# Initial count of one for the back-pressure semaphores of the select, spread and expert phases, with their waits moved to match

A Trainium2 kernel in raw Bass, reviewed for correctness before it was run.

## The reference

~~~python
import math
import jax, jax.numpy as jnp
from jax import lax
import numpy as np
D_MODEL = 1024
BATCH = 1
SEQ = 1024
DEPTH = 1
MEM_LEN = 256
C_CONV = D_MODEL
CONV_WIDTH = 31
SB_HEADS = 16
SB_HEAD_DIM = D_MODEL // SB_HEADS
D_ATT = SB_HEADS * SB_HEAD_DIM
N_BRANCHES = 2
D_IN = 2 * C_CONV + 3 * D_ATT + N_BRANCHES * D_MODEL
Q_BLOCK = 128
XA_HEADS = 4
XA_HEAD_DIM = D_MODEL // XA_HEADS
PEER_HEADS = 8
PEER_KEYS = 128
PEER_EXPERTS = PEER_KEYS * PEER_KEYS
PEER_QDIM = 256
PEER_HALF = PEER_QDIM // 2
PEER_TOPK = 16
TOK_BLOCK = 128
EPS = 1e-6
kernel_name = "hybrid_conv_stickbreak_peer_block"
def rms_norm(x, g):
    xf = x.astype(jnp.float32)
    xf = xf * lax.rsqrt(jnp.mean(xf * xf, axis=-1, keepdims=True) + EPS)
    return (xf * g.astype(jnp.float32)).astype(x.dtype)
def layer_norm(x, g, b):
    xf = x.astype(jnp.float32)
    mu = jnp.mean(xf, axis=-1, keepdims=True)
    var = jnp.mean(jnp.square(xf - mu), axis=-1, keepdims=True)
    y = (xf - mu) * lax.rsqrt(var + EPS)
    return (y * g.astype(jnp.float32) + b.astype(jnp.float32)).astype(x.dtype)
def conformer_conv(glu_in, dw_w, dw_b, ln_g, ln_b, w_proj):
    a, gt = jnp.split(glu_in, 2, axis=-1)
    u = a * jax.nn.sigmoid(gt)
    y = lax.conv_general_dilated(
        u, dw_w[:, None, :], window_strides=(1,),
        padding=[(CONV_WIDTH - 1, 0)],
        dimension_numbers=('NWC', 'WIO', 'NWC'),
        feature_group_count=C_CONV) + dw_b
    y = jax.nn.silu(layer_norm(y, ln_g, ln_b))
    return y @ w_proj
def stick_breaking_attention(q, k, v):
    b, s, h, dh = q.shape
    n_blk = s // Q_BLOCK
    kt = k.transpose(0, 2, 1, 3)
    vt = v.transpose(0, 2, 1, 3)
    qb = q.reshape(b, n_blk, Q_BLOCK, h, dh).transpose(1, 0, 3, 2, 4)
    starts = jnp.arange(n_blk, dtype=jnp.int32) * Q_BLOCK
    key_pos = jnp.arange(s, dtype=jnp.int32)
    scale = 1.0 / math.sqrt(dh)
    def block(args):
        q_blk, t0 = args
        z = jnp.einsum('bhqd,bhkd->bhqk', q_blk, kt).astype(jnp.float32) * scale
        q_pos = t0 + jnp.arange(Q_BLOCK, dtype=jnp.int32)
        causal = key_pos[None, :] < q_pos[:, None]
        log_1m = jnp.where(causal, -jax.nn.softplus(z), 0.0)
        after = lax.cumsum(log_1m, axis=3, reverse=True) - log_1m
        w = jnp.where(causal, jnp.exp(jax.nn.log_sigmoid(z) + after), 0.0)
        return jnp.einsum('bhqk,bhkd->bhqd', w.astype(vt.dtype), vt)
    o = lax.map(block, (qb, starts))
    return o.transpose(1, 0, 3, 2, 4).reshape(b, s, h * dh)
def memory_cross_attention(h, m, w_xq, w_xkv, w_xo):
    b, s, _ = h.shape
    m_len = m.shape[1]
    q = (h @ w_xq).reshape(b, s, XA_HEADS, XA_HEAD_DIM)
    kv = (m @ w_xkv).reshape(b, m_len, 2, XA_HEADS, XA_HEAD_DIM)
    k, v = kv[:, :, 0], kv[:, :, 1]
    sc = jnp.einsum('bshd,bmhd->bhsm', q, k).astype(jnp.float32) / math.sqrt(XA_HEAD_DIM)
    p = jax.nn.softmax(sc, axis=-1).astype(v.dtype)
    o = jnp.einsum('bhsm,bmhd->bshd', p, v).reshape(b, s, D_MODEL)
    return o @ w_xo
def peer_ffn(h, w_pq, sub_keys, u_emb, v_emb):
    b, s, d = h.shape
    q = (h @ w_pq).reshape(b, s, PEER_HEADS, 2, PEER_HALF)
    sc = jnp.einsum('bshpc,pnc->bshpn', q, sub_keys).astype(jnp.float32)
    top_v, top_i = lax.top_k(sc, PEER_TOPK)
    cand = (top_v[..., 0, :, None] + top_v[..., 1, None, :]).reshape(
        b, s, PEER_HEADS, PEER_TOPK * PEER_TOPK)
    best_v, best_i = lax.top_k(cand, PEER_TOPK)
    i1 = jnp.take_along_axis(top_i[..., 0, :], best_i // PEER_TOPK, axis=-1)
    i2 = jnp.take_along_axis(top_i[..., 1, :], best_i % PEER_TOPK, axis=-1)
    expert = i1 * PEER_KEYS + i2
    gate = jax.nn.softmax(best_v, axis=-1)
    n_blk = s // TOK_BLOCK
    def to_blocks(a):
        return a.reshape(b, n_blk, TOK_BLOCK, *a.shape[2:]).swapaxes(0, 1)
    def block(args):
        h_blk, e_blk, g_blk = args
        u = u_emb[e_blk]
        a = jnp.einsum('bthkd,btd->bthk', u, h_blk).astype(jnp.float32)
        act = (jax.nn.gelu(a) * g_blk).astype(h_blk.dtype)
        return jnp.einsum('bthk,bthkd->btd', act, v_emb[e_blk])
    out = lax.map(block, (to_blocks(h), to_blocks(expert), to_blocks(gate)))
    return out.swapaxes(0, 1).reshape(b, s, d)
def setup_inputs(seed: int = 0) -> dict:
    key = jax.random.key(seed)
    ks = jax.random.split(key, 26)
    def nrm(k, shape, scale):
        return jax.random.normal(k, shape, jnp.float32) * scale
    def gain(k, shape):
        return 1.0 + 0.01 * jax.random.normal(k, shape, jnp.float32)
    L = DEPTH
    return {
        "x": nrm(ks[0], (BATCH, SEQ, D_MODEL), 1.0),
        "mem": nrm(ks[1], (BATCH, MEM_LEN, D_MODEL), 1.0),
        "norm_mix_g": gain(ks[2], (L, D_MODEL)),
        "w_in": nrm(ks[3], (L, D_MODEL, D_IN), D_MODEL ** -0.5),
        "b_gate": nrm(ks[4], (L, N_BRANCHES * D_MODEL), 0.1),
        "conv_dw_w": nrm(ks[5], (L, CONV_WIDTH, C_CONV), CONV_WIDTH ** -0.5),
        "conv_dw_b": nrm(ks[6], (L, C_CONV), 0.02),
        "conv_ln_g": gain(ks[7], (L, C_CONV)),
        "conv_ln_b": nrm(ks[8], (L, C_CONV), 0.02),
        "w_conv_out": nrm(ks[9], (L, C_CONV, D_MODEL), C_CONV ** -0.5),
        "w_attn_out": nrm(ks[10], (L, D_ATT, D_MODEL), D_ATT ** -0.5),
        "w_out": nrm(ks[11], (L, D_MODEL, D_MODEL), D_MODEL ** -0.5),
        "norm_xattn_g": gain(ks[12], (L, D_MODEL)),
        "norm_mem_g": gain(ks[13], (L, D_MODEL)),
        "w_xq": nrm(ks[14], (L, D_MODEL, D_MODEL), D_MODEL ** -0.5),
        "w_xkv": nrm(ks[15], (L, D_MODEL, 2 * D_MODEL), D_MODEL ** -0.5),
        "w_xo": nrm(ks[16], (L, D_MODEL, D_MODEL), D_MODEL ** -0.5),
        "norm_ffn_g": gain(ks[17], (L, D_MODEL)),
        "w_peer_q": nrm(ks[18], (L, D_MODEL, PEER_HEADS * PEER_QDIM), D_MODEL ** -0.5),
        "peer_sub_keys": nrm(ks[19], (L, 2, PEER_KEYS, PEER_HALF), PEER_HALF ** -0.5),
        "peer_u": nrm(ks[20], (L, PEER_EXPERTS, D_MODEL), D_MODEL ** -0.5),
        "peer_v": nrm(ks[21], (L, PEER_EXPERTS, D_MODEL), PEER_HEADS ** -0.5),
        "norm_final_g": gain(ks[22], (D_MODEL,)),
    }
def reference(x, mem, norm_mix_g, w_in, b_gate, conv_dw_w, conv_dw_b, conv_ln_g, conv_ln_b,
              w_conv_out, w_attn_out, w_out, norm_xattn_g, norm_mem_g, w_xq, w_xkv, w_xo,
              norm_ffn_g, w_peer_q, peer_sub_keys, peer_u, peer_v, norm_final_g):
    b, s, _ = x.shape
    splits = [2 * C_CONV, 2 * C_CONV + D_ATT, 2 * C_CONV + 2 * D_ATT, 2 * C_CONV + 3 * D_ATT]
    for l in range(DEPTH):
        h = rms_norm(x, norm_mix_g[l])
        proj = h @ w_in[l]
        conv_in, q, k, v, gate_logits = jnp.split(proj, splits, axis=-1)
        gates = jax.nn.sigmoid(gate_logits + b_gate[l])
        g_conv, g_attn = jnp.split(gates, 2, axis=-1)
        conv_out = conformer_conv(conv_in, conv_dw_w[l], conv_dw_b[l],
                                  conv_ln_g[l], conv_ln_b[l], w_conv_out[l])
        attn = stick_breaking_attention(q.reshape(b, s, SB_HEADS, SB_HEAD_DIM),
                                        k.reshape(b, s, SB_HEADS, SB_HEAD_DIM),
                                        v.reshape(b, s, SB_HEADS, SB_HEAD_DIM))
        attn_out = attn @ w_attn_out[l]
        x = x + (g_conv * conv_out + g_attn * attn_out) @ w_out[l]
        h = rms_norm(x, norm_xattn_g[l])
        m = rms_norm(mem, norm_mem_g[l])
        x = x + memory_cross_attention(h, m, w_xq[l], w_xkv[l], w_xo[l])
        h = rms_norm(x, norm_ffn_g[l])
        x = x + peer_ffn(h, w_peer_q[l], peer_sub_keys[l], peer_u[l], peer_v[l])
    return rms_norm(x, norm_final_g)
_drawn_inputs = setup_inputs
def setup_inputs(seed=0):
    import zlib
    import numpy as np
    out = dict(_drawn_inputs(seed))
    spreads = {}
    factors = {'norm_mix_g': 4.025,
     'conv_ln_g': 5.307,
     'conv_ln_b': 3.843,
     'norm_xattn_g': 8.0,
     'norm_mem_g': 8.0,
     'norm_ffn_g': 26.352,
     'norm_final_g': 31.792}
    for name, (base, spread) in spreads.items():
        noise = np.random.default_rng([zlib.crc32(name.encode()), seed]).standard_normal(out[name].shape)
        drawn = base * np.exp(spread * noise) if base else spread * noise
        out[name] = __import__('jax').numpy.asarray(drawn.astype(out[name].dtype))
    for name, factor in factors.items():
        out[name] = (out[name] * factor).astype(out[name].dtype)
    return out
~~~

## The kernel before

This version passed the check below.

Parts that the change does not touch are left out, as marked.

~~~python
from contextlib import ExitStack
import numpy as np
import concourse.bass as bass
from concourse import mybir
P = 128
D = 1024
T = 1024
M = 256
NC = D // P
NT = T // P
H = 512
TAPS = 31
PAD = TAPS - 1
SB_HD = 64
XH = 4
PH = 8
KEYS = 128
TOPK = 16
EPS = 1e-6
LOWEST = -3.4028235e38
F32 = mybir.dt.float32
F32R = mybir.dt.float32r
U32 = mybir.dt.uint32
ALU = mybir.AluOpType
ACT = mybir.ActivationFunctionType
AX = mybir.AxisListType
ds = bass.ds
class Phase:
# ... lines 29 to 32 left out
    def sb(self, name, shape, dt=F32):
        return self.tensors.enter_context(self.nc.sbuf_tensor(f"{self.tag}_{name}", shape, dt))
    def ps(self, name, shape):
        return self.tensors.enter_context(self.nc.psum_tensor(f"{self.tag}_{name}", shape, F32))
    def sem(self, name, start=0):
        self.sems.append(self.nc.alloc_semaphore(name=f"{self.tag}_{name}"))
# ... lines 39 to 74 left out
def mixer_phase(nc, xT, gain, wstream, conv_w, h_out, y_out, attn_out):
    with Phase(nc, "mix") as m:
        NW = 5
        NG = 2 * NW
# ... lines 79 to 140 left out
        NCELL = len(cells)
        col0 = [max(0, kb - 4 * qh) * P for qh, kb in cells]
        masked = [kb >= 4 * qh for qh, kb in cells]
        NMASK = sum(masked)
# ... lines 145 to 414 left out
def merge_phase(nc, xT, h_in, y_in, attn_in, wstream, ln_g, ln_b, gate_b, x_out):
    with Phase(nc, "merge") as m:
        NW = 4
# ... lines 418 to 435 left out
        c_loaded = m.sem("c_loaded")
        ones_made = m.sem("ones_made")
        mean_sum = m.sem("mean_sum")
        mean_made = m.sem("mean_made")
# ... lines 440 to 484 left out
        def _(pool):
            nc.gpsimd.memset(ones[:], 1.0).then_inc(ones_made, 1)
        @block.tensor
        def _(pe):
            pe.wait_ge(ones_made, 1)
            for k in range(NC):
                if k % 4 == 0:
# ... lines 492 to 594 left out
def cross_attention_phase(nc, x_in, gain, memT, mem_gain, wstream, x_out):
    with Phase(nc, "xattn") as m:
        NW = 6
        HC = 2
        MT = M // P
# ... lines 600 to 650 left out
        GH = 2 * NW
        GROUPS = [("q", 0, 0), ("q", 0, 1), ("q", 1, 0), ("q", 1, 1), ("k", 0, 0), ("k", 1, 0), ("v", 0, 0), ("v", 1, 0)]
        NGR = len(GROUPS)
# ... lines 654 to 847 left out
def select_phase(nc, x_in, gain, keysT, wstream, h_out, sel_out):
    with Phase(nc, "select") as m:
        K = TOPK
# ... lines 851 to 859 left out
        sc = m.sb("sc", [P, 2, NT, KEYS])
        sc2 = m.sb("sc2", [P, 2, NT, KEYS])
        top = m.sb("top", [P, 2, NT, K])
        idx = m.sb("idx", [P, 2, NT, K], U32)
        idxf = m.sb("idxf", [P, 2, NT, K])
        cand = m.sb("cand", [P, NT, K * K])
        cand2 = m.sb("cand2", [P, NT, K * K])
        best = m.sb("best", [P, NT, K])
        bidx = m.sb("bidx", [P, NT, K], U32)
        part = m.sb("part", [P, 2, NT, K], U32)
        partf = m.sb("partf", [P, 2, NT, K])
        iota16 = m.sb("iota16", [P, K])
        hit = m.sb("hit", [P, NT, K, K])
        shifted = m.sb("shifted", [P, NT, K])
        expv = m.sb("expv", [P, NT, K])
        total, inv = m.sb("total", [P, NT]), m.sb("inv", [P, NT])
        res = m.sb("res", [P, 3, NT, PH, K])
        resT = m.sb("resT", [P, 3, T])
        gemm = m.ps("gemm", [P, 2, H])
        scps = m.ps("scps", [P, 2, NT, KEYS])
        turned = m.ps("turned", [P, 2, H])
        x_loaded = [m.sem(f"x_loaded{i}") for i in range(2)]
        c_loaded = m.sem("c_loaded")
        made = m.sem("made")
        sq_made, sq_used, h_made = m.sem("sq_made"), m.sem("sq_used"), m.sem("h_made")
        w_loaded = [m.sem(f"w_loaded{c}") for c in range(2)]
        w_used = m.sem("w_used")
        group_done = m.sem("group_done")
        evicted = [m.sem(f"evicted{b}") for b in range(2)]
        scored = m.sem("scored")
        sc_made = m.sem("sc_made")
        first8, index8, cut8, last8, index16 = [m.sem(n) for n in ("first8", "index8", "cut8", "last8", "index16")]
        idxf_made = m.sem("idxf_made")
        cand_made = m.sem("cand_made")
        cfirst8, cindex8, ccut8, clast8, cindex16 = [m.sem(n) for n in ("cfirst8", "cindex8", "ccut8", "clast8", "cindex16")]
        part_made, partf_made = m.sem("part_made"), m.sem("partf_made")
        hit_step = m.sem("hit_step")
        shift_made, exp_made, gate_step = m.sem("shift_made"), m.sem("exp_made"), m.sem("gate_step")
        res_made = m.sem("res_made")
        turn_done, turn_read = m.sem("turn_done"), m.sem("turn_read")
        held = m.sem("held")
        h_stored, stored = m.sem("h_stored"), m.sem("stored")
        block = m.block()
        @block.sync
        def _(sync):
            for i in range(2):
                sync.dma_start(xT[:, 4 * i:4 * i + 4], x_in[:, 4 * i:4 * i + 4]).then_inc(x_loaded[i], 16)
            sync.dma_start(g_sb[:], gain).then_inc(c_loaded, 16)
            sync.dma_start(keys[:], keysT).then_inc(c_loaded, 16)
            for c in range(2):
                sync.dma_start(w_sb[:, c], wstream[c]).then_inc(w_loaded[c], 16)
            sync.wait_ge(h_made, NC)
            sync.dma_start(h_out, hT[:]).then_inc(h_stored, 16)
            with sync.Fori(0, PH - 1) as hd:
                for c in range(2):
                    sync.wait_ge(w_used, hd * 2 + (c + 1))
                    sync.dma_start(w_sb[:, c], wstream[ds(hd * 2 + (2 + c), 1)].rearrange("a p c n -> (a p) c n")
                                   ).then_inc(w_loaded[c], 16)
            sync.wait_ge(turn_read, 6)
            sync.dma_start(sel_out, resT[:]).then_inc(stored, 16)
            sync.wait_ge(h_stored, 16)
            sync.wait_ge(stored, 16)
        @block.gpsimd
        def _(pool):
            nc.gpsimd.memset(ones[:], 1.0).then_inc(made, 1)
            nc.gpsimd.iota(iota16[:], pattern=[[1, K]], base=0, channel_multiplier=0,
                           allow_small_or_imprecise_dtypes=True).then_inc(made, 1)
            pool.wait_ge(made, 2)
            nc.gpsimd.affine_select(out=ident[:], in_=ones[:], pattern=[[-1, P]], compare_op=ALU.is_equal, fill=0.0,
                                    base=0, channel_multiplier=1).then_inc(made, 1)
        @block.tensor
        def _(pe):
            pe.wait_ge(made, 3)
            for k in range(NC):
                pe.wait_ge(sq_made, k + 1)
                for h in range(2):
                    mm = nc.tensor.matmul(gemm[:, h], ones[:], sq[:, k % 2, h * H:h * H + H], start=(k == 0), stop=(k == NC - 1))
                mm.then_inc(sq_used, 1)
            pe.wait_ge(h_made, NC)
            pe.wait_ge(c_loaded, 32)
            with pe.Fori(0, PH) as hd:
                for c in range(2):
                    pe.wait_ge(w_loaded[c], hd * 16 + 16)
                    for h in range(2):
                        pe.wait_ge(evicted[h], hd * 2 + (c + 1))
                        for k in range(NC):
                            mm = nc.tensor.matmul(gemm[:, h], w_sb[:, c, k], hT[:, k, h * H:h * H + H],
                                                  start=(k == 0), stop=(k == NC - 1))
                        mm.then_inc(group_done, 1)
                    pe.wait_ge(group_done, hd * 4 + (2 * c + 2))
                    pe.sem_inc(w_used, 1)
                for c in range(2):
                    pe.wait_ge(evicted[1], hd * 2 + (c + 2))
                    pe.wait_ge(evicted[0], hd * 2 + (c + 2))
                    pe.wait_ge(sc_made, hd * 2)
                    for t in range(NT):
                        mm = nc.tensor.matmul(scps[:, c, t], qT[:, c, t * P:t * P + P], keys[:, c], start=True, stop=True)
                    mm.then_inc(scored, 1)
            pe.wait_ge(res_made, 3 * PH)
            for g in range(6):
                r, b = g // 2, g % 2
                if g >= 2:
                    pe.wait_ge(turn_read, g - 1)
                for x in range(4):
                    mm = nc.tensor.transpose(turned[:, b, x * P:x * P + P],
                                             res[:, r, 4 * (g % 2) + x].rearrange("p h k -> p (h k)"), ident[:])
                mm.then_inc(turn_done, 1)
        @block.scalar
        def _(act):
            for k in range(NC):
                act.wait_ge(x_loaded[k // 4], 16)
                if k >= 2:
                    act.wait_ge(sq_used, k - 1)
                nc.scalar.activation(sq[:, k % 2], xT[:, k], ACT.Square).then_inc(sq_made, 1)
            norm.root(nc, act)
            nc.scalar.preload_act_table(ACT.Exp)
            with act.Fori(0, PH) as hd:
                for c in range(2):
                    for h in range(2):
                        act.wait_ge(group_done, hd * 4 + (2 * c + h + 1))
                        act.wait_ge(scored, hd * 2)
                        nc.scalar.activation(qT[:, c, h * H:h * H + H], gemm[:, h], ACT.Copy).then_inc(evicted[h], 1)
                for c in range(2):
                    act.wait_ge(scored, hd * 2 + (c + 1))
                    act.wait_ge(index16, hd * 16)
                    nc.scalar.activation(sc[:, c], scps[:, c], ACT.Copy).then_inc(sc_made, 1)
                act.wait_ge(shift_made, hd + 1)
                nc.scalar.activation(expv[:], shifted[:], ACT.Exp).then_inc(exp_made, 1)
            for g in range(6):
                act.wait_ge(turn_done, g + 1)
                nc.scalar.activation(resT[:, g // 2, (g % 2) * H:(g % 2) * H + H], turned[:, g % 2], ACT.Copy).then_inc(turn_read, 1)
        def alone(dve, sem, value):
            dve.wait_ge(sem, value)
            dve.sem_inc(held, 1)
        @block.vector
        def _(dve):
            dve.wait_ge(sq_used, NC)
            norm.start(nc, dve, [(slice(h * H, h * H + H), gemm[:, h]) for h in range(2)], lambda h: evicted[h])
            norm.finish(nc, dve)
            dve.wait_ge(norm.made, 1)
            dve.wait_ge(c_loaded, 32)
            for k in range(NC):
                nc.vector.scalar_tensor_tensor(out=hT[:, k], in0=xT[:, k], scalar=g_sb[:, k:k + 1], in1=norm.rstd[:],
                                               op0=ALU.mult, op1=ALU.mult).then_inc(h_made, 1)
            units = [(c, t) for c in range(2) for t in range(NT)]
            NU = len(units)
            with dve.Fori(0, PH) as hd:
                alone(dve, sc_made, hd * 2 + 2)
                for c, t in units:
                    nc.vector.max(top[:, c, t, 0:8], sc[:, c, t]).then_inc(first8, 1)
                alone(dve, first8, hd * NU + NU)
                for c, t in units:
                    nc.vector.max_index(idx[:, c, t, 0:8], top[:, c, t, 0:8], sc[:, c, t]).then_inc(index8, 1)
                    nc.vector.match_replace(sc2[:, c, t], top[:, c, t, 0:8], sc[:, c, t], LOWEST).then_inc(cut8, 1)
                alone(dve, cut8, hd * NU + NU)
                for c, t in units:
                    nc.vector.max(top[:, c, t, 8:16], sc2[:, c, t]).then_inc(last8, 1)
                alone(dve, last8, hd * NU + NU)
                for c, t in units:
                    nc.vector.max_index(idx[:, c, t, 8:16], top[:, c, t, 8:16], sc2[:, c, t]).then_inc(index16, 1)
                for t in range(NT):
                    nc.vector.tensor_tensor(cand[:, t].rearrange("p (a b) -> p a b", b=K),
                                            top[:, 0, t].unsqueeze(2).to_broadcast([P, K, K]),
                                            top[:, 1, t].unsqueeze(1).to_broadcast([P, K, K]), ALU.add).then_inc(cand_made, 1)
                dve.wait_ge(index8, hd * NU + NU)
                dve.wait_ge(index16, hd * NU + NU)
                nc.vector.tensor_copy(idxf[:], idx[:]).then_inc(idxf_made, 1)
                alone(dve, cand_made, hd * NT + NT)
                for t in range(NT):
                    nc.vector.max(best[:, t, 0:8], cand[:, t]).then_inc(cfirst8, 1)
                alone(dve, cfirst8, hd * NT + NT)
                for t in range(NT):
                    nc.vector.max_index(bidx[:, t, 0:8], best[:, t, 0:8], cand[:, t]).then_inc(cindex8, 1)
                    nc.vector.match_replace(cand2[:, t], best[:, t, 0:8], cand[:, t], LOWEST).then_inc(ccut8, 1)
                alone(dve, ccut8, hd * NT + NT)
                for t in range(NT):
                    nc.vector.max(best[:, t, 8:16], cand2[:, t]).then_inc(clast8, 1)
                alone(dve, clast8, hd * NT + NT)
                for t in range(NT):
                    nc.vector.max_index(bidx[:, t, 8:16], best[:, t, 8:16], cand2[:, t]).then_inc(cindex16, 1)
                nc.vector.tensor_tensor(shifted[:], best[:], best[:, :, 0:1].to_broadcast([P, NT, K]), ALU.subtract
                                        ).then_inc(shift_made, 1)
                dve.wait_ge(cindex8, hd * NT + NT)
                dve.wait_ge(cindex16, hd * NT + NT)
                nc.vector.tensor_single_scalar(part[:, 0], bidx[:], 4, ALU.logical_shift_right).then_inc(part_made, 1)
                nc.vector.tensor_single_scalar(part[:, 1], bidx[:], K - 1, ALU.bitwise_and).then_inc(part_made, 1)
                dve.wait_ge(part_made, hd * 2 + 2)
                nc.vector.tensor_copy(partf[:], part[:]).then_inc(partf_made, 1)
                dve.wait_ge(partf_made, hd + 1)
                dve.wait_ge(idxf_made, hd + 1)
                for c in range(2):
                    if c == 0:
                        dve.wait_ge(made, 3)
                    dve.wait_ge(res_made, hd * 3 + c)
                    nc.vector.tensor_tensor(hit[:], partf[:, c].unsqueeze(3).to_broadcast([P, NT, K, K]),
                                            iota16[:].unsqueeze(1).unsqueeze(1).to_broadcast([P, NT, K, K]), ALU.is_equal
                                            ).then_inc(hit_step, 1)
                    dve.wait_ge(hit_step, hd * 4 + (2 * c + 1))
                    nc.vector.tensor_tensor(hit[:], hit[:], idxf[:, c].unsqueeze(2).to_broadcast([P, NT, K, K]), ALU.mult
                                            ).then_inc(hit_step, 1)
                    dve.wait_ge(hit_step, hd * 4 + (2 * c + 2))
                    nc.vector.tensor_reduce(res[:, c, :, ds(hd, 1), :].rearrange("p t a k -> p t (a k)"), hit[:], AX.X, ALU.add
                                            ).then_inc(res_made, 1)
                dve.wait_ge(exp_made, hd + 1)
                nc.vector.tensor_reduce(total[:], expv[:], AX.X, ALU.add).then_inc(gate_step, 1)
                dve.wait_ge(gate_step, hd * 2 + 1)
                nc.vector.reciprocal(inv[:], total[:]).then_inc(gate_step, 1)
                dve.wait_ge(gate_step, hd * 2 + 2)
                nc.vector.tensor_tensor(res[:, 2, :, ds(hd, 1), :].rearrange("p t a k -> p t (a k)"), expv[:],
                                        inv[:].unsqueeze(2).to_broadcast([P, NT, K]), ALU.mult).then_inc(res_made, 1)
def spread_phase(nc, sel_in, g_out):
    with Phase(nc, "spread") as m:
        B = 16
        S = 8
        NS = B // S
        sel = m.sb("sel", [P, 3, T])
        now = m.sb("now", [P, 3, B])
        iota = m.sb("iota", [P, KEYS])
        one1 = m.sb("one1", [P, NS, S, KEYS])
        one2 = m.sb("one2", [P, NS, S, KEYS])
        stage = m.sb("stage", [P, 2, KEYS, P])
        ps = m.ps("g", [P, NS, 2, 4, KEYS])
        loaded = m.sem("loaded")
        iota_made = m.sem("iota_made")
        now_made = m.sem("now_made")
        ones_made = m.sem("ones_made")
        g_done = m.sem("g_done")
        staged = m.sem("staged")
        stored = [m.sem(f"stored{b}") for b in range(2)]
        block = m.block()
        STEPS = P // B
        def tiles(eng, body):
            with eng.Fori(0, NT // 2) as tt:
                for par in range(2):
                    with eng.Fori(0, STEPS) as st:
                        body(tt, par, st)
        def steps(tt, par, st):
            return tt * (2 * STEPS) + (st + par * STEPS)
        @block.sync
        def _(sync):
            sync.dma_start(sel[:], sel_in).then_inc(loaded, 16)
            with sync.Fori(0, NT // 2) as tt:
                for par in range(2):
                    sync.wait_ge(staged, tt * (2 * STEPS * 4) + (par + 1) * STEPS * 4)
                    sync.dma_start(g_out.rearrange("a p t -> p a t")[:, :, ds(tt * (2 * P) + par * P, P)],
                                   stage[:, par]).then_inc(stored[par], 16)
            for b in range(2):
                sync.wait_ge(stored[b], 16 * (NT // 2))
        @block.gpsimd
        def _(pool):
            nc.gpsimd.iota(iota[:], pattern=[[1, KEYS]], base=0, channel_multiplier=0,
                           allow_small_or_imprecise_dtypes=True).then_inc(iota_made, 1)
        @block.vector
        def _(dve):
            dve.wait_ge(loaded, 16)
            dve.wait_ge(iota_made, 1)
            def body(tt, par, st):
                n = steps(tt, par, st)
                dve.wait_ge(ones_made, n * NS)
                nc.vector.tensor_copy(now[:], sel[:, :, ds(n * B, B)]).then_inc(now_made, 1)
                dve.wait_ge(now_made, n + 1)
                for s in range(NS):
                    dve.wait_ge(g_done, n * (2 * NS))
                    for x in range(S):
                        t = s * S + x
                        nc.vector.tensor_scalar(one1[:, s, x], iota[:], now[:, 0, t:t + 1], None, ALU.is_equal)
                        last = nc.vector.tensor_scalar(one2[:, s, x], iota[:], now[:, 1, t:t + 1], now[:, 2, t:t + 1],
                                                       ALU.is_equal, ALU.mult)
                    last.then_inc(ones_made, 1)
            tiles(dve, body)
        @block.tensor
        def _(pe):
            def body(tt, par, st):
                n = steps(tt, par, st)
                for s in range(NS):
                    pe.wait_ge(ones_made, n * NS + (s + 1))
                    for b in range(2):
                        pe.wait_ge(staged, n * (2 * NS))
                        for x in range(4):
                            mm = nc.tensor.matmul(ps[:, s, b, x], one1[:, s, 4 * b + x], one2[:, s, 4 * b + x],
                                                  start=True, stop=True)
                        mm.then_inc(g_done, 1)
            tiles(pe, body)
        @block.scalar
        def _(act):
            def body(tt, par, st):
                n = steps(tt, par, st)
                act.wait_ge(stored[par], tt * 16)
                for s in range(NS):
                    for b in range(2):
                        act.wait_ge(g_done, n * (2 * NS) + (2 * s + b + 1))
                        nc.scalar.activation(stage[:, par, :, ds(st * B + (s * S + 4 * b), 4)],
                                             ps[:, s, b].rearrange("p t i -> p i t"), ACT.Copy).then_inc(staged, 1)
            tiles(act, body)
def expert_phase(nc, h_in, x_in, g_in, u_stream, v_stream, final_gain, out):
    with Phase(nc, "expert") as m:
        E = 2
        NG = KEYS // E
        NQ = 4
        QC = NC // NQ
        QG = 2 * QC
        SG = NQ * QG
        hhi = m.sb("hhi", [P, NC, T], F32R)
        hlo = m.sb("hlo", [P, NC, T], F32R)
        acc = m.sb("acc", [P, NC, T])
        g_sb = m.sb("gain", [P, NC])
        ones = m.sb("ones", [P, P])
        uraw = m.sb("uraw", [P, E, NC, P])
        uhi = m.sb("uhi", [P, E, NC, P], F32R)
        ulo = m.sb("ulo", [P, E, NC, P], F32R)
        vraw = m.sb("vraw", [P, NQ, E, QC * P])
        vhi = m.sb("vhi", [P, NQ, E, QC * P], F32R)
        vlo = m.sb("vlo", [P, NQ, E, QC * P], F32R)
        graw = m.sb("graw", [P, E, T])
        act = m.sb("act", [P, E, T])
        ahi = m.sb("ahi", [P, 2, E, T], F32R)
        alo = m.sb("alo", [P, 2, E, T], F32R)
        aps = m.ps("a", [P, E, 2, H])
        ops = m.ps("o", [P, QC, 2, H])
        h_loaded = [m.sem(f"h_loaded{b}") for b in range(2)]
        x_loaded, c_loaded = m.sem("x_loaded"), m.sem("c_loaded")
        ones_made = m.sem("ones_made")
        hhi_made, hlo_made = m.sem("hhi_made"), m.sem("hlo_made")
        u_loaded = [m.sem(f"u_loaded{e}") for e in range(E)]
        g_loaded = [m.sem(f"g_loaded{e}") for e in range(E)]
        v_loaded = [m.sem(f"v_loaded{q}") for q in range(NQ)]
        uhi_made, ulo_made = m.sem("uhi_made"), m.sem("ulo_made")
        vhi_made, vlo_made = m.sem("vhi_made"), m.sem("vlo_made")
        a_done = m.sem("a_done")
        gelu_made = m.sem("gelu_made")
        gated = m.sem("gated")
        ahi_made, alo_made = m.sem("ahi_made"), m.sem("alo_made")
        o_done = m.sem("o_done")
        added = m.sem("added")
        sq_made, sq_used, sum_read = m.sem("sq_made"), m.sem("sq_used"), [m.sem(f"sum_read{h}") for h in range(2)]
        step, rooted = m.sem("step"), m.sem("rooted")
        y_made, stored = m.sem("y_made"), m.sem("stored")
        block = m.block()
        def groups(eng, body):
            with eng.Fori(0, NG // 2 - 1) as gg:
                for par in range(2):
                    body(gg * 2 + par, par, False)
            for par in range(2):
                body(NG - 2 + par, par, par == 1)
        @block.sync
        def _(sync):
            for k in range(NC):
                if k >= 2:
                    sync.wait_ge(hhi_made, k - 1)
                    sync.wait_ge(hlo_made, k - 1)
                sync.dma_start(act[:, k % 2], h_in[:, k]).then_inc(h_loaded[k % 2], 16)
                if k == 1:
                    for e in range(E):
                        sync.dma_start(uraw[:, e], u_stream[e]).then_inc(u_loaded[e], 16)
            for e in range(E):
                sync.dma_start(graw[:, e], g_in[e]).then_inc(g_loaded[e], 16)
            for q in range(NQ):
                sync.dma_start(vraw[:, q], v_stream[0, q]).then_inc(v_loaded[q], 16)
            sync.dma_start(acc[:], x_in).then_inc(x_loaded, 16)
            sync.dma_start(g_sb[:], final_gain).then_inc(c_loaded, 16)
            with sync.Fori(0, NG - 1) as g:
                for e in range(E):
# ... lines 1222 to 1234 left out
            for k in range(NC):
                sync.wait_ge(y_made, k + 1)
                sync.dma_start(out[:, k], acc[:, k]).then_inc(stored, 16)
            sync.wait_ge(stored, 16 * NC)
        def split_low(eng, low, raw, high):
            return eng.tensor_tensor(low, raw, high.bitcast(F32), ALU.subtract)
        @block.gpsimd
        def _(pool):
            nc.gpsimd.memset(ones[:], 1.0).then_inc(ones_made, 1)
            for e in range(E):
                pool.wait_ge(uhi_made, e + 1)
                split_low(nc.gpsimd, ulo[:, e], uraw[:, e], uhi[:, e]).then_inc(ulo_made, 1)
            def body(g, par, last):
                if not last:
                    for e in range(E):
                        pool.wait_ge(uhi_made, g * E + (E + e + 1))
                        split_low(nc.gpsimd, ulo[:, e], uraw[:, e], uhi[:, e]).then_inc(ulo_made, 1)
                for q in range(NQ):
                    pool.wait_ge(vhi_made, g * NQ + (q + 1))
                    split_low(nc.gpsimd, vlo[:, q], vraw[:, q], vhi[:, q]).then_inc(vlo_made, 1)
            groups(pool, body)
        @block.scalar
        def _(act_eng):
            for e in range(E):
                act_eng.wait_ge(u_loaded[e], 16)
                nc.scalar.activation(uhi[:, e], uraw[:, e], ACT.Copy).then_inc(uhi_made, 1)
            for k in range(NC):
                act_eng.wait_ge(h_loaded[k % 2], 16 * (k // 2 + 1))
                nc.scalar.activation(hhi[:, k], act[:, k % 2], ACT.Copy).then_inc(hhi_made, 1)
            act_eng.wait_ge(hlo_made, NC)
            nc.scalar.preload_act_table(ACT.Gelu_apprx_tanh)
            def body(g, par, last):
                for e in range(E):
                    for h in range(2):
                        act_eng.wait_ge(a_done, g * (2 * E) + (2 * e + h + 1))
                        act_eng.wait_ge(alo_made, g * E)
                        nc.scalar.activation(act[:, e, h * H:h * H + H], aps[:, e, h], ACT.Gelu_apprx_tanh
                                             ).then_inc(gelu_made, 1)
                    if not last:
                        act_eng.wait_ge(u_loaded[e], g * 16 + 32)
                        act_eng.wait_ge(ulo_made, g * E + (e + 1))
                        nc.scalar.activation(uhi[:, e], uraw[:, e], ACT.Copy).then_inc(uhi_made, 1)
                    act_eng.wait_ge(gated, g * E + (e + 1))
                    act_eng.wait_ge(o_done, g * SG)
                    nc.scalar.activation(ahi[:, par, e], act[:, e], ACT.Copy).then_inc(ahi_made, 1)
                for q in range(NQ):
                    act_eng.wait_ge(v_loaded[q], g * 16 + 16)
                    act_eng.wait_ge(o_done, g * SG + (q + 1) * QG)
                    nc.scalar.activation(vhi[:, q], vraw[:, q], ACT.Copy).then_inc(vhi_made, 1)
            groups(act_eng, body)
            for k in range(NC):
                act_eng.wait_ge(added, QG + NG * SG)
                if k >= 2:
                    act_eng.wait_ge(sq_used, k - 1)
                nc.scalar.activation(act[:, k % 2], acc[:, k], ACT.Square).then_inc(sq_made, 1)
            act_eng.wait_ge(step, 1)
            nc.scalar.activation(graw[:, 1], act[:, 1], ACT.Sqrt).then_inc(rooted, 1)
        @block.vector
        def _(dve):
            for k in range(NC):
                dve.wait_ge(hhi_made, k + 1)
                split_low(nc.vector, hlo[:, k], act[:, k % 2], hhi[:, k]).then_inc(hlo_made, 1)
            dve.wait_ge(x_loaded, 16)
            def body(g, par, last):
                for e in range(E):
                    dve.wait_ge(gelu_made, g * (2 * E) + (2 * e + 2))
                    dve.wait_ge(g_loaded[e], g * 16 + 16)
                    nc.vector.tensor_tensor(act[:, e], act[:, e], graw[:, e], ALU.mult).then_inc(gated, 1)
                    dve.wait_ge(ahi_made, g * E + (e + 1))
                    split_low(nc.vector, alo[:, par, e], act[:, e], ahi[:, par, e]).then_inc(alo_made, 1)
                for w in range(SG):
                    q, d, h = w // QG, w // 2 % QC, w % 2
                    k = q * QC + d
                    dve.wait_ge(o_done, g * SG + (SG + w + 1))
                    nc.vector.tensor_tensor(acc[:, k, h * H:h * H + H], acc[:, k, h * H:h * H + H], ops[:, d, h], ALU.add
                                            ).then_inc(added, 1)
            groups(dve, body)
            dve.wait_ge(sq_used, NC)
            mean, inv, rstd = graw[:, 0], act[:, 1], graw[:, 1]
            for h in range(2):
                nc.vector.tensor_scalar(mean[:, h * H:h * H + H], aps[:, 0, h], 1.0 / D, EPS, ALU.mult, ALU.add
                                        ).then_inc(sum_read[h], 1)
                dve.wait_ge(sum_read[h], 1)
            nc.vector.reciprocal(inv, mean).then_inc(step, 1)
            dve.wait_ge(rooted, 1)
            nc.vector.tensor_tensor(inv, mean, rstd, ALU.mult).then_inc(step, 1)
            dve.wait_ge(step, 2)
            nc.vector.tensor_tensor(inv, inv, rstd, ALU.mult).then_inc(step, 1)
            dve.wait_ge(step, 3)
            nc.vector.tensor_scalar(inv, inv, -0.5, 1.5, ALU.mult, ALU.add).then_inc(step, 1)
            dve.wait_ge(step, 4)
            nc.vector.tensor_tensor(rstd, rstd, inv, ALU.mult).then_inc(step, 1)
            dve.wait_ge(step, 5)
            dve.wait_ge(c_loaded, 16)
            for k in range(NC):
                nc.vector.scalar_tensor_tensor(out=acc[:, k], in0=acc[:, k], scalar=g_sb[:, k:k + 1], in1=rstd,
                                               op0=ALU.mult, op1=ALU.mult).then_inc(y_made, 1)
        @block.tensor
        def _(pe):
            pe.sem_inc(o_done, SG)
            pe.sem_inc(added, QG)
            pe.wait_ge(hlo_made, NC)
            def stage1(g):
                for e in range(E):
                    pe.wait_ge(uhi_made, g * E + (e + 1))
                    pe.wait_ge(ulo_made, g * E + (e + 1))
                    for h in range(2):
                        if not (isinstance(g, int) and g == 0):
                            pe.wait_ge(gelu_made, g * (2 * E) + (2 * e + h + 1 - 2 * E))
                        hs = slice(h * H, h * H + H)
                        for k in range(NC):
                            nc.tensor.matmul(aps[:, e, h], uhi[:, e, k], hhi[:, k, hs], start=(k == 0), stop=False)
                            nc.tensor.matmul(aps[:, e, h], uhi[:, e, k], hlo[:, k, hs], start=False, stop=False)
                            mm = nc.tensor.matmul(aps[:, e, h], ulo[:, e, k], hhi[:, k, hs], start=False, stop=(k == NC - 1))
                        mm.then_inc(a_done, 1)
            def stage2(g, par):
                pe.wait_ge(ahi_made, g * E + E)
                pe.wait_ge(alo_made, g * E + E)
                for w in range(SG):
                    q, d, h = w // QG, w // 2 % QC, w % 2
                    if w % QG == 0:
                        pe.wait_ge(vlo_made, g * NQ + (q + 1))
                    pe.wait_ge(added, g * SG + (w + 1))
                    hs, dp = slice(h * H, h * H + H), slice(d * P, d * P + P)
                    for e in range(E):
                        nc.tensor.matmul(ops[:, d, h], vhi[:, q, e, dp], ahi[:, par, e, hs], start=(e == 0), stop=False)
                        nc.tensor.matmul(ops[:, d, h], vhi[:, q, e, dp], alo[:, par, e, hs], start=False, stop=False)
                        mm = nc.tensor.matmul(ops[:, d, h], vlo[:, q, e, dp], ahi[:, par, e, hs], start=False, stop=(e == E - 1))
                    mm.then_inc(o_done, 1)
            stage1(0)
            def body(g, par, last):
                if not last:
                    stage1(g + 1)
                stage2(g, par)
            groups(pe, body)
            pe.wait_ge(ones_made, 1)
            for k in range(NC):
                pe.wait_ge(sq_made, k + 1)
                for h in range(2):
                    mm = nc.tensor.matmul(aps[:, 0, h], ones[:], act[:, k % 2, h * H:h * H + H], start=(k == 0), stop=(k == NC - 1))
                mm.then_inc(sq_used, 1)
def build(nc, a, out):
    def scratch(name, shape):
        return nc.dram_tensor(name, shape, F32).ap()
    full = [P, NC, T]
    h1, conv, attn = scratch("h1", full), scratch("conv", full), scratch("attn", full)
    x1, x2, h3 = scratch("x1", full), scratch("x2", full), scratch("h3", full)
# ... lines 1382 to 1388 left out
def kernel(x, mem, norm_mix_g, w_in, b_gate, conv_dw_w, conv_dw_b, conv_ln_g, conv_ln_b,
# ... lines 1390 to 1429 left out
    aps = {n: nc.dram_tensor(n, list(t.shape), F32, kind="ExternalInput").ap() for n, t in arrays.items()}
    out = nc.dram_tensor("out", [P, NC, T], F32, kind="ExternalOutput").ap()
# ... lines 1432 to 1436 left out
~~~

## The change

Several semaphores in the looped phases are waited on with a register value that is zero on the first trip. The change gives each of them an initial count of one through `m.sem(..., start=1)` and adds one to every wait on it. Every wait in the loops then names a count of at least one, while the order among engines stays as it was. The data path, buffers and instruction order are untouched.

~~~diff
--- before.py
+++ after.py
@@ -885,18 +885,19 @@
         w_loaded = [m.sem(f"w_loaded{c}") for c in range(2)]
         w_used = m.sem("w_used")
         group_done = m.sem("group_done")
         evicted = [m.sem(f"evicted{b}") for b in range(2)]
-        scored = m.sem("scored")
-        sc_made = m.sem("sc_made")
-        first8, index8, cut8, last8, index16 = [m.sem(n) for n in ("first8", "index8", "cut8", "last8", "index16")]
+        scored = m.sem("scored", start=1)
+        sc_made = m.sem("sc_made", start=1)
+        first8, index8, cut8, last8 = [m.sem(n) for n in ("first8", "index8", "cut8", "last8")]
+        index16 = m.sem("index16", start=1)
         idxf_made = m.sem("idxf_made")
         cand_made = m.sem("cand_made")
         cfirst8, cindex8, ccut8, clast8, cindex16 = [m.sem(n) for n in ("cfirst8", "cindex8", "ccut8", "clast8", "cindex16")]
         part_made, partf_made = m.sem("part_made"), m.sem("partf_made")
         hit_step = m.sem("hit_step")
         shift_made, exp_made, gate_step = m.sem("shift_made"), m.sem("exp_made"), m.sem("gate_step")
-        res_made = m.sem("res_made")
+        res_made = m.sem("res_made", start=1)
         turn_done, turn_read = m.sem("turn_done"), m.sem("turn_read")
         held = m.sem("held")
         h_stored, stored = m.sem("h_stored"), m.sem("stored")
         block = m.block()
@@ -950,13 +951,13 @@
                     pe.sem_inc(w_used, 1)
                 for c in range(2):
                     pe.wait_ge(evicted[1], hd * 2 + (c + 2))
                     pe.wait_ge(evicted[0], hd * 2 + (c + 2))
-                    pe.wait_ge(sc_made, hd * 2)
+                    pe.wait_ge(sc_made, hd * 2 + 1)
                     for t in range(NT):
                         mm = nc.tensor.matmul(scps[:, c, t], qT[:, c, t * P:t * P + P], keys[:, c], start=True, stop=True)
                     mm.then_inc(scored, 1)
-            pe.wait_ge(res_made, 3 * PH)
+            pe.wait_ge(res_made, 3 * PH + 1)
             for g in range(6):
                 r, b = g // 2, g % 2
                 if g >= 2:
                     pe.wait_ge(turn_read, g - 1)
@@ -976,13 +977,13 @@
             with act.Fori(0, PH) as hd:
                 for c in range(2):
                     for h in range(2):
                         act.wait_ge(group_done, hd * 4 + (2 * c + h + 1))
-                        act.wait_ge(scored, hd * 2)
+                        act.wait_ge(scored, hd * 2 + 1)
                         nc.scalar.activation(qT[:, c, h * H:h * H + H], gemm[:, h], ACT.Copy).then_inc(evicted[h], 1)
                 for c in range(2):
-                    act.wait_ge(scored, hd * 2 + (c + 1))
-                    act.wait_ge(index16, hd * 16)
+                    act.wait_ge(scored, hd * 2 + (c + 1) + 1)
+                    act.wait_ge(index16, hd * 16 + 1)
                     nc.scalar.activation(sc[:, c], scps[:, c], ACT.Copy).then_inc(sc_made, 1)
                 act.wait_ge(shift_made, hd + 1)
                 nc.scalar.activation(expv[:], shifted[:], ACT.Exp).then_inc(exp_made, 1)
             for g in range(6):
@@ -1003,9 +1004,9 @@
                                                op0=ALU.mult, op1=ALU.mult).then_inc(h_made, 1)
             units = [(c, t) for c in range(2) for t in range(NT)]
             NU = len(units)
             with dve.Fori(0, PH) as hd:
-                alone(dve, sc_made, hd * 2 + 2)
+                alone(dve, sc_made, hd * 2 + 2 + 1)
                 for c, t in units:
                     nc.vector.max(top[:, c, t, 0:8], sc[:, c, t]).then_inc(first8, 1)
                 alone(dve, first8, hd * NU + NU)
                 for c, t in units:
@@ -1021,9 +1022,9 @@
                     nc.vector.tensor_tensor(cand[:, t].rearrange("p (a b) -> p a b", b=K),
                                             top[:, 0, t].unsqueeze(2).to_broadcast([P, K, K]),
                                             top[:, 1, t].unsqueeze(1).to_broadcast([P, K, K]), ALU.add).then_inc(cand_made, 1)
                 dve.wait_ge(index8, hd * NU + NU)
-                dve.wait_ge(index16, hd * NU + NU)
+                dve.wait_ge(index16, hd * NU + NU + 1)
                 nc.vector.tensor_copy(idxf[:], idx[:]).then_inc(idxf_made, 1)
                 alone(dve, cand_made, hd * NT + NT)
                 for t in range(NT):
                     nc.vector.max(best[:, t, 0:8], cand[:, t]).then_inc(cfirst8, 1)
@@ -1049,9 +1050,9 @@
                 dve.wait_ge(idxf_made, hd + 1)
                 for c in range(2):
                     if c == 0:
                         dve.wait_ge(made, 3)
-                    dve.wait_ge(res_made, hd * 3 + c)
+                    dve.wait_ge(res_made, hd * 3 + c + 1)
                     nc.vector.tensor_tensor(hit[:], partf[:, c].unsqueeze(3).to_broadcast([P, NT, K, K]),
                                             iota16[:].unsqueeze(1).unsqueeze(1).to_broadcast([P, NT, K, K]), ALU.is_equal
                                             ).then_inc(hit_step, 1)
                     dve.wait_ge(hit_step, hd * 4 + (2 * c + 1))
@@ -1081,12 +1082,12 @@
         ps = m.ps("g", [P, NS, 2, 4, KEYS])
         loaded = m.sem("loaded")
         iota_made = m.sem("iota_made")
         now_made = m.sem("now_made")
-        ones_made = m.sem("ones_made")
-        g_done = m.sem("g_done")
-        staged = m.sem("staged")
-        stored = [m.sem(f"stored{b}") for b in range(2)]
+        ones_made = m.sem("ones_made", start=1)
+        g_done = m.sem("g_done", start=1)
+        staged = m.sem("staged", start=1)
+        stored = [m.sem(f"stored{b}", start=1) for b in range(2)]
         block = m.block()
         STEPS = P // B
         def tiles(eng, body):
             with eng.Fori(0, NT // 2) as tt:
@@ -1099,13 +1100,13 @@
         def _(sync):
             sync.dma_start(sel[:], sel_in).then_inc(loaded, 16)
             with sync.Fori(0, NT // 2) as tt:
                 for par in range(2):
-                    sync.wait_ge(staged, tt * (2 * STEPS * 4) + (par + 1) * STEPS * 4)
+                    sync.wait_ge(staged, tt * (2 * STEPS * 4) + (par + 1) * STEPS * 4 + 1)
                     sync.dma_start(g_out.rearrange("a p t -> p a t")[:, :, ds(tt * (2 * P) + par * P, P)],
                                    stage[:, par]).then_inc(stored[par], 16)
             for b in range(2):
-                sync.wait_ge(stored[b], 16 * (NT // 2))
+                sync.wait_ge(stored[b], 16 * (NT // 2) + 1)
         @block.gpsimd
         def _(pool):
             nc.gpsimd.iota(iota[:], pattern=[[1, KEYS]], base=0, channel_multiplier=0,
                            allow_small_or_imprecise_dtypes=True).then_inc(iota_made, 1)
@@ -1114,13 +1115,13 @@
             dve.wait_ge(loaded, 16)
             dve.wait_ge(iota_made, 1)
             def body(tt, par, st):
                 n = steps(tt, par, st)
-                dve.wait_ge(ones_made, n * NS)
+                dve.wait_ge(ones_made, n * NS + 1)
                 nc.vector.tensor_copy(now[:], sel[:, :, ds(n * B, B)]).then_inc(now_made, 1)
                 dve.wait_ge(now_made, n + 1)
                 for s in range(NS):
-                    dve.wait_ge(g_done, n * (2 * NS))
+                    dve.wait_ge(g_done, n * (2 * NS) + 1)
                     for x in range(S):
                         t = s * S + x
                         nc.vector.tensor_scalar(one1[:, s, x], iota[:], now[:, 0, t:t + 1], None, ALU.is_equal)
                         last = nc.vector.tensor_scalar(one2[:, s, x], iota[:], now[:, 1, t:t + 1], now[:, 2, t:t + 1],
@@ -1131,11 +1132,11 @@
         def _(pe):
             def body(tt, par, st):
                 n = steps(tt, par, st)
                 for s in range(NS):
-                    pe.wait_ge(ones_made, n * NS + (s + 1))
+                    pe.wait_ge(ones_made, n * NS + (s + 1) + 1)
                     for b in range(2):
-                        pe.wait_ge(staged, n * (2 * NS))
+                        pe.wait_ge(staged, n * (2 * NS) + 1)
                         for x in range(4):
                             mm = nc.tensor.matmul(ps[:, s, b, x], one1[:, s, 4 * b + x], one2[:, s, 4 * b + x],
                                                   start=True, stop=True)
                         mm.then_inc(g_done, 1)
@@ -1143,12 +1144,12 @@
         @block.scalar
         def _(act):
             def body(tt, par, st):
                 n = steps(tt, par, st)
-                act.wait_ge(stored[par], tt * 16)
+                act.wait_ge(stored[par], tt * 16 + 1)
                 for s in range(NS):
                     for b in range(2):
-                        act.wait_ge(g_done, n * (2 * NS) + (2 * s + b + 1))
+                        act.wait_ge(g_done, n * (2 * NS) + (2 * s + b + 1) + 1)
                         nc.scalar.activation(stage[:, par, :, ds(st * B + (s * S + 4 * b), 4)],
                                              ps[:, s, b].rearrange("p t i -> p i t"), ACT.Copy).then_inc(staged, 1)
             tiles(act, body)
 def expert_phase(nc, h_in, x_in, g_in, u_stream, v_stream, final_gain, out):
@@ -1187,10 +1188,10 @@
         vhi_made, vlo_made = m.sem("vhi_made"), m.sem("vlo_made")
         a_done = m.sem("a_done")
         gelu_made = m.sem("gelu_made")
         gated = m.sem("gated")
-        ahi_made, alo_made = m.sem("ahi_made"), m.sem("alo_made")
-        o_done = m.sem("o_done")
+        ahi_made, alo_made = m.sem("ahi_made"), m.sem("alo_made", start=1)
+        o_done = m.sem("o_done", start=1)
         added = m.sem("added")
         sq_made, sq_used, sum_read = m.sem("sq_made"), m.sem("sq_used"), [m.sem(f"sum_read{h}") for h in range(2)]
         step, rooted = m.sem("step"), m.sem("rooted")
         y_made, stored = m.sem("y_made"), m.sem("stored")
@@ -1266,21 +1267,21 @@
             def body(g, par, last):
                 for e in range(E):
                     for h in range(2):
                         act_eng.wait_ge(a_done, g * (2 * E) + (2 * e + h + 1))
-                        act_eng.wait_ge(alo_made, g * E)
+                        act_eng.wait_ge(alo_made, g * E + 1)
                         nc.scalar.activation(act[:, e, h * H:h * H + H], aps[:, e, h], ACT.Gelu_apprx_tanh
                                              ).then_inc(gelu_made, 1)
                     if not last:
                         act_eng.wait_ge(u_loaded[e], g * 16 + 32)
                         act_eng.wait_ge(ulo_made, g * E + (e + 1))
                         nc.scalar.activation(uhi[:, e], uraw[:, e], ACT.Copy).then_inc(uhi_made, 1)
                     act_eng.wait_ge(gated, g * E + (e + 1))
-                    act_eng.wait_ge(o_done, g * SG)
+                    act_eng.wait_ge(o_done, g * SG + 1)
                     nc.scalar.activation(ahi[:, par, e], act[:, e], ACT.Copy).then_inc(ahi_made, 1)
                 for q in range(NQ):
                     act_eng.wait_ge(v_loaded[q], g * 16 + 16)
-                    act_eng.wait_ge(o_done, g * SG + (q + 1) * QG)
+                    act_eng.wait_ge(o_done, g * SG + (q + 1) * QG + 1)
                     nc.scalar.activation(vhi[:, q], vraw[:, q], ACT.Copy).then_inc(vhi_made, 1)
             groups(act_eng, body)
             for k in range(NC):
                 act_eng.wait_ge(added, QG + NG * SG)
@@ -1304,9 +1305,9 @@
                     split_low(nc.vector, alo[:, par, e], act[:, e], ahi[:, par, e]).then_inc(alo_made, 1)
                 for w in range(SG):
                     q, d, h = w // QG, w // 2 % QC, w % 2
                     k = q * QC + d
-                    dve.wait_ge(o_done, g * SG + (SG + w + 1))
+                    dve.wait_ge(o_done, g * SG + (SG + w + 1) + 1)
                     nc.vector.tensor_tensor(acc[:, k, h * H:h * H + H], acc[:, k, h * H:h * H + H], ops[:, d, h], ALU.add
                                             ).then_inc(added, 1)
             groups(dve, body)
             dve.wait_ge(sq_used, NC)
@@ -1348,9 +1349,9 @@
                             mm = nc.tensor.matmul(aps[:, e, h], ulo[:, e, k], hhi[:, k, hs], start=False, stop=(k == NC - 1))
                         mm.then_inc(a_done, 1)
             def stage2(g, par):
                 pe.wait_ge(ahi_made, g * E + E)
-                pe.wait_ge(alo_made, g * E + E)
+                pe.wait_ge(alo_made, g * E + E + 1)
                 for w in range(SG):
                     q, d, h = w // QG, w // 2 % QC, w % 2
                     if w % QG == 0:
                         pe.wait_ge(vlo_made, g * NQ + (q + 1))
~~~

## The check

The check is the build for the chip, then a run in the instruction-level simulator with its race detector on. The run must end, and the outputs must be finite and agree with the reference within bounds. The ways it can end:

A. it passes
B. a data race: two accesses to the same memory (SBUF, PSUM or DRAM) that nothing orders, a PSUM bank conflict among them
C. a semaphore race: a wait that different increments can meet, or an increment or clear that is not ordered with a wait and can change what the wait sees
D. deadlock or hang: instructions wait on each other for ever, whether the build finds the cycle, the simulator stops, or the run times out
E. NaN or inf turns up in an output or on the way
F. wrong values: finite, but they differ from the reference by more than the check allows
G. a read of memory that was never written or still holds another tile's data, or an access out of bounds
H. the build refuses the kernel: no space, an operand or instruction that the hardware rules do not allow, or a check of the builder such as low-precision accumulation
I. the chip stops the program with an error

## The review, before the run

The edit touches only semaphore counts. The main fault it could have is a wait left behind, which would be one count too loose, or a wait shifted on a semaphore that did not get a start. Each semaphore is traced below.

**select**
- `scored`: PE adds two per head. ACT waits `hd * 2 + 1` before overwriting `qT`, and `hd * 2 + (c + 1) + 1` before reading `scps`. At head 0 these are 1, 2 and 3 against a start of 1 and two increments. All uses moved.
- `sc_made`: ACT adds two per head. PE waits `hd * 2 + 1` and DVE waits `hd * 2 + 2 + 1`. At head 1 PE needs 3, so both copies of head 0 are done before `scps` is overwritten.
- `index16`: 16 per head. ACT waits `hd * 16 + 1` and DVE waits `hd * NU + NU + 1`, which is 17 at head 0. `cindex16` is a separate semaphore and rightly stays at zero.
- `res_made`: three per head. DVE waits `hd * 3 + c + 1`. PE's final wait is `3 * PH + 1` = 25, against 1 + 24.

**spread** (n runs 0 to 63, NS = 2)
- `ones_made`: two per step. DVE waits `n * NS + 1` and PE waits `n * NS + (s + 1) + 1`.
- `g_done`: four per step. DVE waits `n * (2 * NS) + 1`. ACT waits up to 4n + 5, which equals the count after the step's fourth increment.
- `staged`: four per step. PE waits 4n + 1. Sync waits `... + (par + 1) * STEPS * 4 + 1`, first 33, against 1 + 32.
- `stored[par]`: 16 per DMA, four DMAs. ACT waits `tt * 16 + 1` and sync ends on 65 = 1 + 64. Only one DMA per parity is in flight, because the next needs `staged`, which ACT raises only after this wait. A partial completion therefore cannot satisfy 17.

**expert** (E = 2, QG = 4, SG = 16)
- `alo_made`: two per group. ACT waits `g * E + 1` and PE waits `g * E + E + 1`. At group 0 PE needs 3 = 1 + 2.
- `o_done`: start 1, then `pe.sem_inc(o_done, SG)`, then 16 per group. ACT waits 16g + 1 and 16g + 5, 9, 13, 17. DVE waits `g * SG + (SG + w + 1) + 1`, which is 18 for the first matmul group, and the count there is 1 + 16 + 1. The largest wait is 1041, where it was 1040.
- `added` keeps its QG credit and has no start. Its waits `g * SG + (w + 1)` and `QG + NG * SG` are correctly unchanged.
- The elided sync lines reload `uraw`, `graw` and `vraw`. The consumers of those buffers are announced by `uhi_made`, `ulo_made`, `gated`, `vhi_made` and `vlo_made`, none of which changed.

**Deadlock.** Each shifted wait that was for 0 on the first trip needs exactly 1, which the start supplies, so no wait depends on a later increment that it did not depend on before. This assumes `start` takes effect. The parameter already exists in `def sem(self, name, start=0)`, but the body is not shown.

**Races.** If the start is posted before the block and behind a barrier, it precedes every other increment. The tightest case is `o_done`: an unordered start could leave ACT's wait for 1 satisfiable by either the start or PE's credit of 16. The other starts are safe even then, since the producing engine is itself gated by the first-trip wait or by work behind it.

**Least trusted place.** `stored` in the spread phase is a DMA semaphore that now starts at 1. The Trainium skill's page "DMA: Bandwidth & Descriptors" advises that such a semaphore be zero at first DMA use and be waited on in multiples of 16. Arithmetically 17, 33, 49 and 65 fall exactly on completed transfers, so only an explicit check of that convention would object.

**Unchanged and safe.** Shapes, PSUM banks, buffer reuse, dtypes and numerics are as in the version that passed. The extra `+ 1` on a loop expression is ordinary register arithmetic of a kind already used in the waits.

Chances: A 83%, B 2%, C 6%, D 4%, E 0.5%, F 0.5%, G 0.5%, H 3%, I 0.5%.

Forecast: A

## The result

The version passed the check.

## Which parts matter

Each of these was run through the same check:

- the change without its part at lines 889 to 954 (from `scored = m.sem("scored")`) of the kernel before: deadlocked ("DeadlockException: Deadlock detected! / simulate(): machine quiescent with 41 timeline(s) still parked — deadlock: /   core 0 I-6411: parked on DeviceAcquire { device: Engine { engine: PE, component: WAIT_STAGE }, role: OTHER, parts: DeviceParts { mask: 65535, mode: 0 } }")
- the change without its part at lines 1053 to 1103 (from `dve.wait_ge(res_made, hd * 3 + c)`) of the kernel before: failed with a data race ("RaceCondition: Single-core race (core 0) / WRITE(select_hit) without proper synchronization with prior op READ(select_hit) which is DVE instruction #1244, but this WRITE is only synchronized with DVE instructions through #1243. / Prior Instruction I-6800 : DVE TensorReduce out=[dt.float32@select_res_set:R[DVE_tmp_6803][[3072, 128], [128, 8], [1, 16]]] in=[dt.float32@select_hit_set:[[2048, 128], [16, 128], [1, 16]]] op=AluOpType.add axis=AxisListType.X  update:S[select_res_made]++1")
- the change without its part at lines 1147 to 1270 (from `act.wait_ge(stored[par], tt * 16)`) of the kernel before: read memory that it had not written, or went out of bounds ("RuntimeError: Attempt to read data for psum tensor spread_g (id: 13) accessed memory that's potentially conflicting with /   - select_gemm (line 36, ")

## Why

The change passed because each shifted semaphore has its start and every printed wait on it moved by the same one. The remaining distance between count and wait is what it was in the version that passed. The full run passed. Three runs with a part left out show what happens when the two sides disagree.

**Waits without the starts (select).** The first run left out the starts of `scored`, `sc_made`, `index16` and `res_made`, and PE's shifted `sc_made` wait. The other waits kept their plus one. It deadlocked.

- In code order on ACT at head 0, `act.wait_ge(scored, hd * 2 + 1)` stands before the first `qT` copy, and that copy raises `evicted`.
- In code order on PE, the second projection (c = 1) waits for `evicted[h]` to reach `hd * 2 + (c + 1)`, which is 2. The scoring matmuls that raise `scored` come after it.
- ACT therefore waits for a scoring that PE reaches only after ACT's copy. This assumes the norm code, which is left out above, raises each `evicted` once.
- The message shows PE parked but names no semaphore, so this cycle comes from the code. In the full change the start of 1 meets ACT's wait.

**A start without its wait (`hit`).** The second run kept `res_made` at a start of 1 but left DVE at `hd * 3 + c`.

- At head 0, c = 1, that is a wait for 1, which the start alone meets.
- The `is_equal` of c = 1 then overwrites `hit` with no wait that needs the `tensor_reduce` of c = 0, which reads it, to be done. The `hit_step` waits ahead of that overwrite name only increments of instructions before the reduce, so none of them covers it.
- The detector reported this kind of pair: a write of `select_hit` against a TensorReduce read. With `hd * 3 + c + 1` the wait is 2, which needs the reduce.
- Both accesses are on DVE, and program order did not satisfy the detector.

**A start without its wait (PSUM).** The third run kept `g_done` at a start of 1 but left ACT at `n * (2 * NS) + (2 * s + b + 1)`.

- At n = 0, s = 0, b = 0 that is 1, so ACT may copy `ps` before any matmul has written it.
- The simulator refused the read of `spread_g` because it touched memory "potentially conflicting" with `select_gemm`. With the extra one the wait is 2: the start plus PE's first increment.

**Not isolated by these runs.**

- Each run stops at its first fault, so the other slips inside each left-out part stayed hidden.
- The second run also lacked the spread starts. DVE's `ones_made` wait for 1 would then have no producer ahead of it (not run).
- The third run also lacked the `alo_made` start. PE's group-0 wait for 3 would find only 2 (not run).
- `o_done` without its start would fall one short already at DVE's last wait of group 0, 33 against 1 + 16 + 16 less the missing 1 (not run).

For these places, the evidence is the counts and the full pass. The body of `sem` is left out above. The first deadlock and the full pass together show that `start` does supply the count.

## On a chip

The spread phase's `stored` semaphores now start at 1 and are waited on at 1, 17, 33, 49 and 65. The Trainium skill's page "DMA: Bandwidth & Descriptors" asks that a DMA semaphore be 0 at first DMA use and be waited on in multiples of 16. The simulator accepted this, and no chip run is shown.

## The review in hindsight

The forecast was right. The deciding step was listing every printed wait on each shifted semaphore with numbers, together with the remark that each shifted wait that was for 0 on the first trip "needs exactly 1, which the start supplies". The first run with a part left out shows that sentence carries the result: without the starts, the program deadlocks. The opening remark, that a wait left behind would be "one count too loose", is what the second and third runs show.

One real gap is that the select section checks `res_made` by totals only. It does not say that this wait is the sole guard between the c = 0 `tensor_reduce` of `hit` and the c = 1 overwrite of it. That was one of the two places where a loose wait showed itself. Naming the buffer there would have made the check stronger.

The review marked the `start` behaviour as an assumption because the body is left out. The runs now support it. Its choice of `stored` as the least trusted place remains a question for a chip, since the simulator raised no objection.

## What to carry to other kernels

When a semaphore's initial count changes, list every wait on it on every engine, including the final waits after the loops, and move them all by the same amount. For a semaphore that a DMA raises, first look at the page's advice that it be 0 at its first DMA use; the simulator accepted a start of 1 for the sync DMAs here. A start without its wait can let a consumer run one step early; here that gave a data race in one place and a read of memory not yet written in another. A wait without its start can close a cycle on the first trip. Also name the buffer each wait guards: even two instructions of one engine were reported as a race when the semaphore between them was one count loose.
